# A change to a kernel

A Trainium2 kernel in raw Bass. Each change is traced through the code before it is run; then its result is given, and at the end why.

## The inputs

From the reference program:

~~~python
D_MODEL = 1024
BATCH = 1
SEQ = 1024
DEPTH = 2
DEC_BATCH = 8
DEC_SEQ = 8
PAST_LEN = 512
PAGE_SIZE = 128
N_MIXERS = 2
N_GDN = (DEPTH + 1) // 2
N_NSA = DEPTH // 2
GDN_HEADS = 8
GDN_DK = 128
GDN_DV = 128
GDN_CONV = 4
GDN_CHUNK = 64
GDN_QKV = GDN_HEADS * (2 * GDN_DK + GDN_DV)
GDN_IN = GDN_QKV + GDN_HEADS * GDN_DV + 2 * GDN_HEADS
NSA_HEADS = 16
NSA_KV_GROUPS = 2
NSA_HPG = NSA_HEADS // NSA_KV_GROUPS
NSA_DH = 64
NSA_KV_DIM = NSA_KV_GROUPS * NSA_DH
CMP_LEN = 32
CMP_STRIDE = 16
CMP_HID = 256
SEL_BLOCK = 64
SEL_TOP = 16
WINDOW = 512
Q_BLOCK = 128
NSA_IN = NSA_HEADS * NSA_DH + 6 * NSA_KV_DIM + 3 * NSA_HEADS
D_FF = ((-(-8 * D_MODEL // 3) + 255) // 256) * 256
RMS_EPS = 1e-6
L2_EPS = 1e-6
NEG_BIG = -1e30
kernel_name = 'hybrid_gdn_nsa_decoder_step'
~~~

The reference program's inputs, by name, type and shape:

~~~text
x_prompt: float32 [1, 1024, 1024]
x_sample: float32 [8, 8, 1024]
cache_nsa_kv: float32 [1, 40, 128, 4, 2, 64]
cache_nsa_win: float32 [1, 8, 512, 2, 2, 64]
state_gdn: float32 [1, 8, 8, 128, 128]
state_gdn_conv: float32 [1, 8, 3, 3072]
page_table: int32 [8, 4]
norm1_w: float32 [2, 1024]
norm2_w: float32 [2, 1024]
final_norm_w: float32 [1024]
gdn_w_in: float32 [1, 1024, 4112]
gdn_conv_w: float32 [1, 4, 3072]
gdn_A_log: float32 [1, 8]
gdn_dt_bias: float32 [1, 8]
gdn_norm_w: float32 [1, 128]
gdn_w_out: float32 [1, 1024, 1024]
nsa_w_in: float32 [1, 1024, 1840]
nsa_pe_k: float32 [1, 32, 64]
nsa_pe_v: float32 [1, 32, 64]
nsa_cmp_w1_k: float32 [1, 2048, 256]
nsa_cmp_w2_k: float32 [1, 256, 64]
nsa_cmp_w1_v: float32 [1, 2048, 256]
nsa_cmp_w2_v: float32 [1, 256, 64]
nsa_w_out: float32 [1, 1024, 1024]
ffn_w_in: float32 [2, 1024, 5632]
ffn_w_out: float32 [2, 2816, 1024]
~~~

## The kernel

This version passes the check below. Parts that the changes do not touch are left out, as marked.

~~~python
from contextlib import ExitStack
import numpy as np
import concourse.bass as bass
from concourse import mybir
F32 = mybir.dt.float32
I32 = mybir.dt.int32
ALU = mybir.AluOpType
ACT = mybir.ActivationFunctionType
AX = mybir.AxisListType
ds = bass.ds
P = 128
D = 1024
# ... lines 13 to 16 left out
NT = TP + NS
# ... lines 18 to 31 left out
CH = [(0, 363), (363, 363), (726, 362)]
LEVELS_C = (2, 4, 8, 16)
CONST = {}
def const_table():
# ... lines 36 to 45 left out
    add("ones", np.ones((P, P)))
    add("eps", np.full((P, 1), EPS))
    add("eps_dk", np.full((P, 1), EPS * P))
    add("one", np.ones((P, 1)))
# ... lines 50 to 109 left out
    c.ps = ctx.enter_context(nc.psum_tensor("ps", [P, 4096], F32))
# ... lines 111 to 114 left out
def const(c, name):
    o, w = CONST[name]
    return c.ct[:, o:o + w]
# ... lines 118 to 122 left out
def bank(c, b, n=1):
    return c.ps[:, 512 * b:512 * (b + n)]
def proj_acc(c, first):
    return [bank(c, first + b)[:, 0:n] for b, (_, n) in enumerate(CH)]
def proj_psum(c, slot):
    o = 1536 * slot
    return [c.ps[:, o + 512 * b:o + 512 * b + n] for b, (_, n) in enumerate(CH)]
def proj_parts(c, first):
    o = 512 * first
    two = c.ps[:, o:o + 1024].rearrange("p (b n) -> p b n", b=2)[:, :, 0:CH[1][1]]
    return [(0, CH[2][0], two), (CH[2][0], CH[2][1], c.ps[:, o + 1024:o + 1024 + CH[2][1]])]
# ... lines 134 to 145 left out
def mm_tile(pe, dst, w, rhs, nk):
    for (o, n), a in zip(CH, dst):
# ... lines 148 to 154 left out
SUB = HT // 2
# ... lines 156 to 162 left out
def square_sum(c, pe, p, half, b):
    for n in range(2):
        o = half * HT + n * SUB
        pe.matmul(bank(c, b + n)[:, 0:SUB], const(c, "ones"), p.ssq[:, o:o + SUB], start=True, stop=False)
        mm = pe.matmul(bank(c, b + n)[:, 0:SUB], const(c, "ones"), p.sq[:, o:o + SUB], start=False, stop=True)
    return mm
def root_of(c, act, p, half, b):
    o = half * HT
    return act.activation(p.sq[:, o:o + HT].rearrange("p (n t) -> p n t", n=2), bank(c, b, 2).rearrange("p (n t) -> p n t", n=2)[:, :, 0:SUB],
                          ACT.Sqrt, bias=const(c, "eps"), scale=1.0 / D)
# ... lines 173 to 179 left out
def mm_first(c, pe, p, tiles, normed, summed):
    for m, (dst, w, done) in enumerate(tiles):
        if m:
            square_sum(c, pe, p, 1, 6).then_inc(summed, 1)
        o, n = CH[0]
        for k in range(KD):
            pe.matmul(dst[0], w[:, k, :], c.xn[:, k, o:o + n], start=(k == 0), stop=(k == KD - 1))
    for dst, w, done in tiles:
        for (o, n), a in zip(CH[1:], dst[1:]):
# ... lines 189 to 221 left out
def out_stage(c, ow, src, npc, rhs, loaded, p, after=None, back=(), first_back=None, late_back=None, arrived=(), carried=None, kept=()):
# ... lines 223 to 226 left out
    lo, hi = slice(0, hk), slice(hk, 2 * hk)
# ... lines 228 to 235 left out
    def tokens(n, half):
        o = (n // PAIRS) * HT + half * SUB
        return slice(o, o + SUB)
# ... lines 239 to 242 left out
    with ExitStack() as ctx:
        pd, cp, u2, x11, x22a, x22b, x12, x21, t1, t2, t3, t4, s1, s2, s3, s4, pa, sqd, added, summed, root, inv = sems(
# ... lines 245 to 247 left out
        with nc.Block() as block:
# ... lines 249 to 297 left out
            def _(pe):
# ... lines 299 to 302 left out
                def step(n):
# ... lines 304 to 361 left out
                    if n == PAIRS + 1:
                        pe.wait_ge(added, added_by(PAIRS - 1, 2))
                        pe.wait_ge(sqd, 4 * PAIRS)
# ... lines 365 to 540 left out
            def _(act):
                if carried:
                    carried.scalar(act)
                for n in range(STEPS):
# ... lines 545 to 552 left out
                    act.activation(p.sq[:, tokens(n, 0)], x(n, 0, 0), ACT.Square).then_inc(sqd, 1)
# ... lines 554 to 557 left out
                    act.activation(p.sq[:, tokens(n, 1)], x(n, 1, 1), ACT.Square).then_inc(sqd, 1)
                    act.wait_ge(x12, n + 1)
                    act.wait_ge(added, added_by(n, 2) + 1)
                    act.activation(p.sq[:, tokens(n, 1)], x(n, 0, 1), ACT.Square).then_inc(sqd, 1)
                    act.wait_ge(x21, n + 1)
                    act.activation(p.sq[:, tokens(n, 0)], x(n, 1, 0), ACT.Square).then_inc(sqd, 1)
            @block.gpsimd
            def _(pool):
                def add_squares(n, which):
                    pool.wait_ge(sqd, 4 * n + which)
# ... lines 568 to 589 left out
def ffn_buffers(c):
# ... lines 591 to 603 left out
    W = HKF * P
# ... lines 605 to 627 left out
def ffn_places(c, f):
# ... lines 629 to 632 left out
    f.E = [f.hid3[:, k:k + 2, 0:512] for k in (20, 12)]
# ... lines 634 to 641 left out
def quad_weights(f):
    W, E = f.W, f.E
    r = [dict(gl=W[0], ul=W[1], uh=W[2], gh=E[0], s1=E[1], s2=W[3], s4=W[4]),
# ... lines 645 to 653 left out
def ffn_stages(c, layer, pre, before, which, after):
# ... lines 655 to 663 left out
    lo, hi = slice(0, HK), slice(HK, KD)
# ... lines 665 to 684 left out
    earlier = [max([m for m in range(q) if place[m] == place[q]], default=None) for q in range(NQ)]
# ... lines 686 to 695 left out
    with ExitStack() as ctx:
# ... lines 697 to 709 left out
        with nc.Block() as block:
            @block.sync
            def _(sp):
# ... lines 713 to 758 left out
                for j, (a, b) in enumerate(((0, 3), (3, 6), (6, 9), (9, 10))):
# ... lines 760 to 1006 left out
            def _(pool):
# ... lines 1008 to 1023 left out
                def sums(g, n):
# ... lines 1025 to 1091 left out
                sums(0, 1)
                for a in range(2):
                    part(a)
                for q in range(NQ):
                    g, j = divmod(q, OUTER)
                    if j == 2:
                        sums(g, 3)
                    if q + 1 < NQ:
                        inner_weights(q + 1)
                    if j == 0:
                        sums(g, 2)
                    elif j == 1 and g:
                        hidden(g - 1, True)
                    elif j == 3:
                        sums(g, 4)
                    elif j == 5:
                        hidden(g, False)
                    elif j == 6 and g + 1 < QUADS:
                        sums(g + 1, 1)
# ... lines 1111 to 1139 left out
BETA, NBETA, GCUM, TAIL, ETOT, LOGA = range(6)
NPAR = 6 * 9
CONV_STEP = 2
NLC = len(LEVELS_C)
NL = NLC + 2
S_LEVELS = (2, 4)
S_AT = (3, 4)
C = 32
STEPS = [("p1", 0), ("p1", 1), ("p2", 0), ("p2", 1)]
for _l in range(NL):
    STEPS.append(("P", _l))
    if _l in S_AT:
        STEPS.append(("sP", S_AT.index(_l)))
    STEPS.append(("Y", _l))
    STEPS += {0: [("s1",)], 1: [("s2",)], S_AT[0]: [("sY", 0)], S_AT[1]: [("sY", 1)]}.get(_l, [])
for _k in range(NC):
    STEPS += [("kS", _k)] * (_k > 0) + [("u", _k), ("dS", _k)]
    STEPS += {1: [("kss",)], 5: [("u2",)]}.get(_k, [])
# ... lines 1158 to 1169 stand in the diff
    return next(FILL[k] for k in (step, step[0]) if k in FILL)
def step_of(count):
    done = 0
    for n, s in enumerate(STEPS[:-1]):
        done += fill_count(s)
        if done >= count:
            return n
    return len(STEPS) - 1
def fill_through(*step):
    return sum(fill_count(s) for s in STEPS[:STEPS.index(step) + 1])
TAPS = [[fill_through("P", l) for l in (1, 2, 3, 4)],
        [fill_through("Y", 5)] * 2 + [fill_through("u", 0), fill_through("u", 1)],
        [fill_through("u", 3)] * 2 + [fill_through("u", 4), fill_through("u", 5)]]
class Turn:
    def __init__(self, parts, more):
        self.left = sorted(parts, key=lambda e: e[0]) if more else []
    def before(self, *step):
        while self.left and step_of(self.left[0][0]) <= STEPS.index(step):
# ... lines 1188 to 1192 left out
def gdn_stage(c):
# ... lines 1194 to 1196 left out
    rq = [take(c, NT) for _ in range(2)]
# ... lines 1198 to 1207 left out
    xtc, ltc, xtd, x64, sml = take(c, NC * C), take(c, NC * C), take(c, TP), take(c, NC * 2 * C), take(c, NS)
    assert c.at <= c.tail, c.at
    eg, gb, e2, lt, ml, x, xt, pp = [c.xTf[:, n * NT:(n + 1) * NT] for n in range(8)]
    xc, mlc = xt[:, 512:512 + NC * C], [ml[:, l * NC * C:(l + 1) * NC * C] for l in range(NLC)]
    ppc, pp64, pp32 = pp[:, 0:NC * C], pp[2 * C:, 256:256 + NC * 2 * C], pp[:, 768:768 + NC * C]
    oS, osq_ = x, xt
    by_batch = [xt[:, n * NB * C:(n + 1) * NB * C] for n in range(2)]
# ... lines 1215 to 1235 left out
    def tile_cols(t):
        return slice(t * P, t * P + (P if t < NC else NS))
# ... lines 1238 to 1246 left out
    PJ = 6
# ... lines 1248 to 1251 left out
    A, B, Dp, E0, E1, S = g0.X, g0.Y, g0.Z, g1.X, g1.Y, g1.Z
# ... lines 1253 to 1260 left out
    def ps(base, g, k, height=None, width=None):
# ... lines 1262 to 1270 left out
    def mask(name, g):
        m = const(c, name)[0:g.r, 0:g.r]
        return m.rearrange("p (o f) -> p o f", o=1).to_broadcast([g.r, g.n, g.r])
    def small(name, n=NC):
        return const(c, name).rearrange("p (o f) -> p o f", o=1).to_broadcast([P, n, C])
    def by_small(a):
        return a.rearrange("p (n f) -> p n f", f=C)
    def tile32(a, r, n):
        return a[r * C:(r + 1) * C, n * C:(n + 1) * C]
    def tiles32(a, r):
        return by_small(a[r * C:(r + 1) * C, :])
    def dense32(a, r, q):
        return a[r * C:(r + 1) * C, 0:TP].rearrange("p (n f) -> p n f", n=NC)[:, :, q * C:(q + 1) * C]
    def half64(q):
        return x64[q * C:(q + 1) * C, :].rearrange("p (n f) -> p n f", n=NC)[:, :, q * C:(q + 1) * C]
    def below64():
        return x64[C:2 * C, :].rearrange("p (n f) -> p n f", n=NC)[:, :, 0:C]
    def sview(a, lo, n):
# ... lines 1289 to 1294 stand in the diff
    p = Norm(2, take(c, NT), take(c, NT))
    bufs = [take(c, HK * P) for _ in range(12)]
    bufs = [bufs[n] for n in (0, 1, 2, 3, 4, 8, 9, 10, 11, 5, 6, 7)]
    assert c.at <= KF * NT
    first = [c.xnf[:, n * HK * SUB:(n + 1) * HK * SUB] for n in range(4)]
    c.at = QKV
    second = [take(c, HK * SUB)]
    c.at = c.W - 3 * HK * SUB
    second += [take(c, HK * SUB) for _ in range(3)]
    ow = OutWeights(c, HK, bufs, first + second, pu)
    w_out = io["gdn_w_out"][0].rearrange("(k p) f -> p k f", p=P)
    def out_w(m, half, buf):
        return [(buf, w_out[:, half * HK:(half + 1) * HK, m * P:(m + 1) * P])]
    AHEAD = 6
    rest = 4 * HK * SUB
    kept = [[c.xnf[:, rest + (2 * n + q) * SUB:rest + (2 * n + q + 1) * SUB] for q in range(2)] for n in range(AHEAD)]
    rest += 2 * AHEAD * SUB
    spare = [c.xnf[:, rest + n * HK * P:rest + (n + 1) * HK * P].rearrange("p (k f) -> p k f", k=HK) for n in range(2)]
# ... lines 1313 to 1323 left out
    def rows_bank(l):
        return bank(c, PJ + l % 2)
    with ExitStack() as ctx:
        names = ["parked", "states_loaded", "states_stored", "state_out", "rows_loaded"] + [f"w{j}_loaded" for j in range(2)]
        (parked, s0l, sns, sto, gl, *wl) = sems(nc, ctx, c, *names)
        (made, taken, hist, conv, sil, sqd, rooted, nconv, kq, vz, vt) = sems(
# ... lines 1330 to 1356 left out
        with nc.Block() as block:
            @block.sync
            def _(sp):
# ... lines 1360 to 1384 left out
                for j in range(2):
                    sp.wait_ge(made, TILE_END[j])
                    sp.dma_start(w[j], w_in[:, :, (j + 2) * D:(j + 2) * D + P]).then_inc(wl[j], 16)
                for j in range(2):
                    sp.wait_ge(made, TILE_END[j + 2])
                    sp.dma_start(w[j], w_in[:, :, j * D + P:j * D + 2 * P]).then_inc(wl[j], 16)
                def head(i, more, later):
                    def reload(j, o):
                        sp.wait_ge(made, i * UNITS_A_HEAD + (UNITS_A_HEAD + TILE_END[j]))
# ... lines 1394 to 1421 left out
                sp.wait_ge(made, HG * UNITS_A_HEAD)
# ... lines 1423 to 1445 left out
            def _(pe):
# ... lines 1447 to 1467 left out
                def gate_product(m, ks, tiles):
                    o, cnt = CH[m]
                    pe.wait_ge(gil, 48)
                    pe.wait_ge(xnd, tiles)
                    for k in ks:
                        mm = pe.matmul(bank(c, (6, 7, 5)[m])[0:16, 0:cnt], wba[:, k, :], c.xn[:, k, o:o + cnt],
# ... lines 1474 to 1489 left out
                def gate_sums():
# ... lines 1491 to 1495 left out
                    pe.matmul(bank(c, 1)[:, 128:192], const(c, "ones"), la, start=True, stop=True)
                    pe.matmul(bank(c, 1)[0:NS, 192:200], const(c, "same_s")[0:NS, :], las, start=True, stop=True).then_inc(pg, 1)
                def turn_gate_rows():
                    pe.wait_ge(step, 10)
                    for x_ in range(2):
                        mm = pe.transpose(bank(c, 4)[0:72, x_ * P:(x_ + 1) * P], by_head[:, x_ * 72:(x_ + 1) * 72], const(c, "ident"))
                    mm.then_inc(rtn, 1)
                def alone():
                    pe.nop(nofuse=True)
                def bank_free(n, u, peeled):
                    if not peeled:
                        pe.wait_ge(taken, n * UNITS_A_HEAD + u - 1)
                    elif u >= 2:
                        pe.wait_ge(taken, u - 1)
                def tile_products(n, j, units, peeled):
                    pe.wait_ge(wl[j % 2], n * 32 + 16 * (j // 2) + 16)
                    for m, u in units:
                        o, cnt = CH[m]
                        bank_free(n, u, peeled)
                        for k in range(KD):
                            mm = pe.matmul(unit_acc(u, m), w[j % 2][:, k, :], c.xn[:, k, o:o + cnt], start=(k == 0), stop=(k == KD - 1))
# ... lines 1517 to 1534 stand in the diff
                        low, mixed, _ = ahead_w[n % 2]
                        for q in range(2):
                            j = 2 * n + q
                            if q == 0:
                                pe.wait_ge(ahl[n % 2], 48 * (n // 2 + 1))
                                pe.wait_ge(yd, HG)
                            else:
                                pe.wait_ge(ahw, n + (2 if n < 2 else 3))
                            if j < 2:
                                pe.wait_ge(cev, NL - 1 + j)
                            else:
                                pe.wait_ge(ahk, j - 1)
                            for k in range(HK):
                                mm = pe.matmul(ahead_acc(j), (mixed if q else low)[:, k, :], (ahead_mixed[n // 4] if q else y_low(n, 0))[:, k, :],
                                               start=(k == 0), stop=(k == HK - 1))
                                if k == HK - 1:
                                    mm.then_inc(ahm, 1)
                                yield
                def head(i, more):
# ... lines 1554 to 1561 left out
                    for gi, g in enumerate(PAIR):
# ... lines 1563 to 1569 left out
                        alone()
# ... lines 1571 to 1577 left out
                    for gi, g in enumerate(PAIR):
# ... lines 1579 to 1582 left out
                        alone()
# ... lines 1584 to 1586 left out
                    for l in range(NL):
# ... lines 1588 to 1596 left out
                        alone()
# ... lines 1598 to 1605 left out
                        alone()
# ... lines 1607 to 1617 left out
                    alone()
# ... lines 1619 to 1622 left out
                    for hf in range(2):
                        r = slice(hf * C, (hf + 1) * C)
# ... lines 1625 to 1629 left out
                    for (o, n), a in zip(CH, proj_acc(c, 3)):
                        mm = pe.matmul(a, const(c, "ones"), osq_[:, o:o + n], start=True, stop=True)
                    mm.then_inc(oss, 1)
                def p_products(l):
                    out = bank(c, 1)
                    for n in range(NC):
# ... lines 1636 to 1638 left out
                        elif l == NLC:
                            for r in (0, 2):
                                o = n * P + (r + 1) * C
                                mm = pe.matmul(tile32(out, r + 1, n), lt[r * C:(r + 1) * C, o:o + C], tile32(xc, r, n), start=True, stop=True)
                        else:
                            mm = pe.matmul(out[2 * C:, n * 2 * C:(n + 1) * 2 * C], lt[0:2 * C, n * P + 2 * C:(n + 1) * P],
                                           x64[0:2 * C, n * 2 * C:(n + 1) * 2 * C], start=True, stop=True)
                    mm.then_inc(pr, 1)
                def y_products(l):
# ... lines 1648 to 1651 left out
                    for n in range(NC):
# ... lines 1653 to 1658 left out
                        else:
                            mm = pe.matmul(out[0:2 * C, n * 2 * C:(n + 1) * 2 * C], pp64[:, n * 2 * C:(n + 1) * 2 * C],
                                           xtd[2 * C:, n * P + 2 * C:(n + 1) * P], start=True, stop=True)
                    mm.then_inc(yr, 1)
                def turn_conv_group(l):
                    if l == 0:
                        pe.wait_ge(nconv, 3 * HG)
                        pe.wait_ge(taken, HG * UNITS_A_HEAD)
# ... lines 1667 to 1672 left out
                def sample_turned(i, fill):
                    fill("s1")
                    pe.wait_ge(zfree, i * 2 + 2)
                    alone()
                    pe.transpose(ps(gs.Z, gs, 0, width=P), blk(kT, gs, 0, P), const(c, "ident"))
                    pe.transpose(ps(gs.Y, gs, 0, width=P), blk(vT, gs, 0, P), const(c, "ident")).then_inc(s1, 1)
                def sample_products(i, fill):
# ... lines 1680 to 1682 left out
                    alone()
                    pe.matmul(ps(gs.Z, gs, 0), blk(kT, gs, 0, P), blk(kT, gs, 0, P), start=True, stop=True)
                    pe.matmul(ps(gs.Y, gs, 0), blk(kT, gs, 0, P), blk(qT, gs, 0, P), start=True, stop=True).then_inc(s2, 1)
                def sample_p(i, l, fill):
# ... lines 1687 to 1693 left out
                    alone()
                    pe.matmul(ps(gs.Z, gs, 0), sml[0:NS, :] if l else blk(ml, gs, 0), blk(x, gs, 0), start=True, stop=True).then_inc(spr, 1)
                def sample_y(i, l, fill):
                    fill("sY", l)
                    pe.wait_ge(spsr, i * 2 + l + 1)
                    alone()
                    a, b = (xt, pp) if l == 0 else (pp, xt)
                    pe.matmul(ps(gs.Y, gs, 0), blk(a, gs, 0), blk(b, gs, 0), start=True, stop=True).then_inc(syr, 1)
                def recurrence(i, fill):
                    for k in range(NC):
# ... lines 1704 to 1724 left out
                        if k == 1:
# ... lines 1726 to 1728 left out
                            alone()
                            for j in range(4):
                                for q in range(2):
                                    for hf in range(2):
                                        b, o = 4 * hf + j, (2 * q + hf) * C
                                        mm = pe.matmul(c.ps[o:o + C, S:S + P], by_batch[q][:, b * C:(b + 1) * C], s0[:, b * P:(b + 1) * P],
                                                       start=(j == 0), stop=(j == 3), skip_group_check=True)
                            mm.then_inc(kss, 1)
                        elif k == 5:
# ... lines 1738 to 1740 left out
                            alone()
                            pe.matmul(c.ps[0:NS, S:S + P], blk(xt, gs, 0), tok(bv, gs, 0), start=True, stop=True).then_inc(u2, 1)
                pe.wait_ge(early, 16)
                for n, t in enumerate(order):
# ... lines 1745 to 1757 left out
                pe.matmul(bank(c, 4)[:, 480:496], const(c, "ones")[0:1, :], row[0:1, :], start=True, stop=True)
                pe.wait_ge(gcp, 2)
                first = stream(0, True)
                for units, then in ((1, turn_gates), (1, gate_sums), (1, turn_gate_rows)):
                    for _ in range(units * UNIT):
# ... lines 1763 to 1770 left out
            def _(act):
# ... lines 1772 to 1777 left out
                def tile_root(n, t):
# ... lines 1779 to 1782 left out
                    act.activation(rts[0:h, t:t + 1], ssum[0:h, t:t + 1], ACT.Sqrt, bias=const(c, "eps")[0:h, :], scale=1.0 / D).then_inc(rtd, 1)
# ... lines 1784 to 1786 left out
                def gate_logs():
# ... lines 1788 to 1790 left out
                    act.activation(t2, t2, ACT.Exp, scale=-1.0).then_inc(a1g, 1)
                    act.wait_ge(a1g, 3)
                    act.activation(t2, t2, ACT.Ln, bias=const(c, "one")).then_inc(a1g, 1)
# ... lines 1794 to 1797 left out
                def take_unit(n, j, m, peeled):
                    u = 3 * j + m if j < 3 else U_Z[m]
                    act.wait_ge(made, n * UNITS_A_HEAD + u + 1)
                    o, cnt = CH[m]
                    acc = unit_acc(u, m)
                    if j == 3:
                        act.activation(nxt[3][:, o:o + cnt], acc, ACT.Copy).then_inc(taken, 1)
# ... lines 1805 to 1809 left out
                    elif m == 0 and not peeled:
                        act.wait_ge(conv, n * 3 - j)
                        act.wait_ge(nconv, n * 3 - j)
                    if m < 2:
                        act.activation(into[:, 3 + o:3 + o + cnt], acc, ACT.Copy).then_inc(taken, 1)
                        return
                    act.activation(into[:, 3 + o:3 + TP], acc[:, 0:TP - o], ACT.Copy)
                    act.activation(sview(into, 3, TS), acc[:, TP - o:].rearrange("p (b t) -> p b t", b=NB), ACT.Copy).then_inc(taken, 1)
                def silu(n, j):
                    act.wait_ge(conv, n * 3 + j + 1)
                    act.activation(nxt[j], nxt[j], ACT.Silu).then_inc(sil, 1)
                def values(n, peeled):
                    act.wait_ge(conv, n * 3 + 3)
                    if not peeled:
                        act.wait_ge(s1, n)
                    act.activation(vT, nxt[2], ACT.Silu).then_inc(vt, 1)
                    if not peeled:
                        act.activation(warm, const(c, "eps"), ACT.Ln)
                def squares(n, j, peeled):
                    act.wait_ge(sil, n * 2 + j + 1)
                    if not peeled:
                        act.wait_ge(kq, n * 2)
                    act.activation(rq[j], nxt[j], ACT.Square).then_inc(sqd, 1)
                def gate(n):
# ... lines 1834 to 1847 stand in the diff
                    act.activation(kept[j // 2][j % 2], ahead_acc(j), ACT.Copy).then_inc(ahk, 1)
                def decays(n):
                    act.wait_ge(gl, n * 32 + 32)
                    act.wait_ge(e2d, n + 1)
                    act.activation(e2, e2, ACT.Exp).then_inc(e2r, 1)
                    act.wait_ge(pc, n + 1)
                    act.activation(eg, gb, ACT.Exp).then_inc(egr, 1)
                def head(i, more):
                    n = i + 1
                    events = [(E[m], lambda j=j, m=m: take_unit(n, j, m, False)) for j, E in ((0, E_Q), (1, E_K), (2, E_V), (3, E_Z)) for m in range(3)]
# ... lines 1858 to 1864 stand in the diff
                    turn = Turn(events, True)
                    for gi, g in enumerate(PAIR):
                        turn.before("p1", gi)
                        act.wait_ge(p1, i * 2 + gi + 1)
                        for k in range(g.n):
                            mm = act.activation(tok(kt, g, k), ps(g.Z, g, k, width=P), ACT.Copy, scale=par(TAIL, g.c0 + k, g.r))
                        mm.then_inc(a1, 1)
                    act.wait_ge(ltr, i * 2 + 2)
                    for r in range(4):
                        mm = act.activation(tiles32(ltc, r), dense32(lt, r, r), ACT.Copy)
                    mm.then_inc(lce, 1)
                    for l in range(NL):
                        turn.before("P", l)
                        if l == NLC:
                            act.wait_ge(xr, i * NL + l)
                            for q in range(2):
                                mm = act.activation(half64(q), tiles32(xc, q), ACT.Copy)
                            mm.then_inc(x64d, 1)
                        act.wait_ge(pr, i * NL + l + 1)
                        if l < NLC:
                            act.activation(ppc, bank(c, 1)[:, 0:NC * C], ACT.Copy).then_inc(psr, 1)
                        elif l == NLC:
                            for r in (1, 3):
                                mm = act.activation(pp32[r * C:(r + 1) * C, :], bank(c, 1)[r * C:(r + 1) * C, 0:NC * C], ACT.Copy, scale=-1.0)
                            mm.then_inc(psr, 1)
                        else:
                            act.activation(pp64, bank(c, 1)[2 * C:, :], ACT.Copy, scale=-1.0).then_inc(psr, 1)
# ... lines 1892 to 1898 left out
                        if l == 0:
                            turn.before("s1")
                            act.wait_ge(s1, i + 1)
                            act.activation(tok(kt, gs, 0), ps(gs.Z, gs, 0, width=P), ACT.Copy, scale=par(TAIL, 8, NS)).then_inc(sa1, 1)
# ... lines 1903 to 1933 left out
                    for o, cnt, acc in proj_parts(c, 3):
                        act.activation(like(pp[:, o:o + cnt], acc), acc, ACT.Ln, bias=const(c, "eps"), scale=1.0 / P).then_inc(ort, 1)
                    act.wait_ge(ort, i * 3 + 3)
                    act.activation(pp, pp, ACT.Exp, scale=-0.5).then_inc(ort, 1)
                act.wait_ge(early, 16)
                act.activation(junk1, const(c, "eps"), ACT.Sqrt)
                for n, t in enumerate(order):
                    tile_root(n, t)
                    keep_half(n, t)
                for m in range(3):
                    act.wait_ge(gpr, m + 1)
                    act.activation(gate_in[:, CH[m][0]:CH[m][0] + CH[m][1]], bank(c, (6, 7, 5)[m])[0:16, 0:CH[m][1]], ACT.Copy).then_inc(gcp, 1)
                for j in range(3):
                    for m in range(3):
                        take_unit(0, j, m, True)
                        if (j, m) == (0, 0):
                            gate_logs()
                        elif (j, m) == (0, 2):
                            gate_exps()
                for j in range(2):
                    silu(0, j)
                    squares(0, j, True)
# ... lines 1956 to 1964 stand in the diff
                decays(0)
                act.wait_ge(z, 5)
                with act.Fori(0, HG - 1) as i:
                    head(i, True)
                head(HG - 1, False)
            @block.vector
            def _(dve):
                dve.sem_inc(sn2, 1)
                dve.sem_inc(yd, 1)
                def keep_vectors():
                    dve.wait_ge(vtr, 1)
                    dve.tensor_copy(c.normw[:, 0:41], bank(c, 7)[:, 0:41])
                    dve.tensor_copy(c.convw[:, :], bank(c, 7)[:, 64:160]).then_inc(vk, 1)
                def invert_tile(n, t):
                    h = height(t)
                    dve.wait_ge(rtd, n + 1)
                    dve.reciprocal(inv9[0:h, t:t + 1], rts[0:h, t:t + 1]).then_inc(ivd, 1)
                def keep_half(n, t):
# ... lines 1983 to 2038 left out
                def conv_tap(n, j, t, settle, first=False):
# ... lines 2040 to 2043 left out
                    if t == 0:
                        dve.wait_ge(hist, n * 3 + j + 1)
                        dve.wait_ge(taken, n * UNITS_A_HEAD + 3 * j + 3)
# ... lines 2047 to 2057 left out
                def normed(n, j):
                    dve.wait_ge(rooted, n * 2 + 2 - j)
                    dve.tensor_tensor((qT, kT)[j], nxt[j], rq[j], ALU.mult).then_inc(kq, 1)
# ... lines 2061 to 2070 left out
                def first_products(n, settle):
                    for gi, g in enumerate(PAIR):
# ... lines 2073 to 2079 left out
                def head(i, more):
# ... lines 2081 to 2090 left out
                    for gi, g in enumerate(PAIR):
# ... lines 2092 to 2094 left out
                    def update(l):
# ... lines 2096 to 2098 left out
                        if l < NLC:
                            settle(dve.tensor_tensor(xc, xc, bank(c, 4)[:, 0:NC * C], ALU.subtract))
                            dve.transpose(xtc, xc).then_inc(xr, 1)
                            dve.wait_ge(xr, i * NL + l + 1)
                        elif l == NLC:
                            dve.tensor_copy(below64(), tiles32(bank(c, 4)[:, 0:NC * C], 1)).then_inc(xr, 1)
                            for r in (2, 0):
                                ins = dve.tensor_copy(dense32(xtd, r, r + 1), tiles32(bank(c, 4)[:, 0:NC * C], r))
                            ins.then_inc(z32, 1)
                        else:
                            dve.tensor_copy(xtd[0:2 * C, :].rearrange("p (n f) -> p n f", n=NC)[:, :, 2 * C:],
                                            bank(c, 4)[0:2 * C, :].rearrange("p (n f) -> p n f", n=NC)).then_inc(xr, 1)
                    def scale(g, up):
# ... lines 2112 to 2114 left out
                    for l in range(NL):
                        turn.before("Y", l)
                        update(l)
                        if l == 0:
# ... lines 2119 to 2124 left out
                            scale(g0, scaled)
# ... lines 2126 to 2136 left out
                        elif l == 2:
                            scale(g1, scaled)
                        elif l in S_AT:
# ... lines 2140 to 2147 left out
                            if l == S_AT[1]:
                                scale(gs, sscaled)
# ... lines 2150 to 2201 left out
                for n, t in enumerate(order):
# ... lines 2203 to 2226 left out
            def _(pool):
# ... lines 2228 to 2235 left out
                def conv_edges(n, j, peeled):
# ... lines 2237 to 2240 left out
                    elif not peeled:
# ... lines 2242 to 2245 left out
                    pool.wait_ge(taken, n * UNITS_A_HEAD + 3 * j + 3)
# ... lines 2247 to 2249 left out
                def head(i, more):
                    turn = Turn([(E[2], lambda j=j: conv_edges(i + 1, j, False)) for j, E in ((0, E_Q), (1, E_K), (2, E_V))], more)
                    if not more:
                        pool.wait_ge(made, HG * UNITS_A_HEAD)
# ... lines 2254 to 2257 left out
                    for l, a in enumerate(mlc):
# ... lines 2259 to 2266 left out
                    for n, r in enumerate((2, 3, 0, 1)):
# ... lines 2268 to 2274 left out
                    for a, t in zip(by_batch, (kT, qT)):
                        for hf in range(2):
                            o = TP + hf * C
                            pool.tensor_tensor(a[:, hf * 4 * C:(hf + 1) * 4 * C].rearrange("p (b t) -> p b t", b=4),
                                               t[:, o:o + C].rearrange("p (o t) -> p o t", o=1).to_broadcast([P, 4, C]),
# ... lines 2280 to 2304 left out
def final_stage(c, before):
# ... lines 2306 to 2309 left out
    with ExitStack() as ctx:
        tr, ev, st_, normed, summed, root, inv = sems(nc, ctx, c, "turned", "evacuated", "rows_stored", "normed", "squares_summed", "rooted",
                                                      "inverted")
        with nc.Block() as block:
            @block.tensor
            def _(pe):
                square_sum(c, pe, before, 1, 6).then_inc(summed, 1)
                for n, (t, k) in enumerate(jobs):
# ... lines 2318 to 2327 left out
            def _(act):
                act.wait_ge(summed, 1)
                root_of(c, act, before, 1, 6).then_inc(root, 1)
                for n, (t, k) in enumerate(jobs):
# ... lines 2332 to 2378 left out
def nsa_project(c, a, pre, before):
# ... lines 2380 to 2398 left out
    lo, hi = slice(0, HK), slice(HK, KD)
# ... lines 2400 to 2410 left out
    def scale(n):
# ... lines 2412 to 2418 left out
    with ExitStack() as ctx:
# ... lines 2420 to 2422 left out
        pw0, pw1, wmix, mm, av, dv, gm, gd, tr, kv, ka, gk, gst, st = sems(
            nc, ctx, c, "pair_w0_loaded", "pair_w1_loaded", "weights_mixed", "product_done", "scalar_done", "vector_done", "gates_multiplied",
            "gates_done", "turned", "rows_kept_vector", "rows_kept_scalar", "gates_kept", "gates_parked", "rows_stored")
        mmd, free, pw = (mm0, mm1), (free0, free1), (pw0, pw1)
        with nc.Block() as block:
            @block.sync
            def _(sp):
                def load(n):
                    for x, tile in enumerate(pairs[n]):
# ... lines 2432 to 2461 left out
            def _(pe):
# ... lines 2463 to 2466 left out
                for m, b in enumerate((6, 7, 0)):
                    if m == 2:
                        pe.wait_ge(free[0], 2)
                    o, n = CH[m]
# ... lines 2471 to 2501 left out
                for n, (t, k0) in enumerate(turns):
# ... lines 2503 to 2525 left out
            def _(act):
                act.wait_ge(summed, 1)
                root_of(c, act, before, 1, 6).then_inc(root, 1)
                for m, b in enumerate((6, 7, 0)):
                    o, n = CH[m]
                    act.wait_ge(gm, m + 1)
                    act.activation(gT[:, o:o + n], bank(c, b)[0:48, 0:n], ACT.Sigmoid).then_inc(gd, 1)
                def part(n, x):
# ... lines 2534 to 2536 left out
                    act.activation(p1[x], acc(x, 0), ACT.Copy, scale=scale(n)).then_inc(av, 1)
                    act.wait_ge(mm, n * 14 + 7 * x + 5)
                    act.activation(into(pairs[n][0], 0, x), acc(x, 0), ACT.Copy, scale=scale(n)).then_inc(av, 1)
# ... lines 2540 to 2542 left out
                for n, (t, k0) in enumerate(turns):
# ... lines 2544 to 2554 left out
            def _(dve):
# ... lines 2556 to 2568 left out
                def part(n, x):
                    def plus(out, more, b):
                        return dve.scalar_tensor_tensor(out=out, in0=acc(x, b), scalar=scale(n), in1=more, op0=ALU.mult, op1=ALU.add)
# ... lines 2572 to 2588 left out
                for n, (t, k0) in enumerate(turns):
# ... lines 2590 to 2608 left out
def compress_stage(c, a):
# ... lines 2610 to 2619 left out
    bias = take(c, 4)
# ... lines 2621 to 2627 left out
    with ExitStack() as ctx:
# ... lines 2629 to 2634 left out
        with nc.Block() as block:
# ... lines 2636 to 2645 left out
            def _(sp):
                for kind, name in enumerate("kv"):
# ... lines 2648 to 2664 left out
            def _(pe):
# ... lines 2666 to 2713 left out
                for n in range(9):
                    m, o = (NCMP, 0) if n == 0 else (NCMPS, 64 + 32 * (n - 1))
                    for g in range(2):
                        r = slice(g * DH, g * DH + m) if n == 0 else slice(0, m)
# ... lines 2718 to 2722 left out
            def _(dve):
# ... lines 2724 to 2739 left out
                def keep_bias(kind):
# ... lines 2741 to 2743 left out
                    for n in range(4):
                        ins = dve.tensor_copy(bias[:, n:n + 1], bank(c, n)[:, NW:NW + 1])
# ... lines 2746 to 2760 left out
            def _(act):
                fetch_pages(act, 0, (2, 3, 4), pgl)
                fetch_pages(act, 1, (2, 3, 4), pgl)
                for kind in range(2):
# ... lines 2765 to 2767 left out
                    for n in range(4):
                        ins = act.activation(hid[:, n, :], bank(c, n)[:, 0:NW], ACT.Silu, bias=bias[:, n:n + 1])
# ... lines 2770 to 2790 left out
def prompt_attention(c, a, samples):
# ... lines 2792 to 2803 left out
    step_of_c = {t: k for k, (t, kind, i) in enumerate(steps) if kind == "c"}
# ... lines 2805 to 2844 left out
    taken = {"v": 0, "a": 0}
    by_order = []
    nring = 0
    for k in range(NK):
        for x in range(len(groups(k))):
# ... lines 2850 to 2852 left out
            taken[keeper[k, x]] += 1
            kept_count[k, x] = taken[keeper[k, x]]
# ... lines 2855 to 2861 left out
    with ExitStack() as ctx:
# ... lines 2863 to 2868 left out
        with nc.Block() as block:
            @block.sync
            def _(sp):
# ... lines 2872 to 2876 left out
                for b in range(NB):
                    for n, k in enumerate((3, 5)):
# ... lines 2879 to 2882 left out
            def _(pe):
# ... lines 2884 to 2889 left out
                def scores(k):
                    t, kind, i = steps[k]
                    if kind == "c":
# ... lines 2893 to 2898 left out
                        for i in range(QT):
                            for g in range(2):
                                r = slice(g * DH, (g + 1) * DH)
# ... lines 2902 to 2916 left out
                    for o in range(0, n * P, 512):
                        m = min(512, n * P - o)
                        masked = o + m == n * P or (kind == "w" and i >= 4)
                        for g in range(2):
                            r = slice(g * DH, (g + 1) * DH)
# ... lines 2922 to 2930 left out
                def turns_of(k):
# ... lines 2932 to 2937 left out
                    for x, gr in enumerate(groups(k)):
                        if order[k, x] >= 3:
                            group_kept(*by_order[order[k, x] - 3])
                        for m, (n, g) in enumerate(gr):
# ... lines 2942 to 2946 left out
                def products_of(k):
# ... lines 2948 to 2954 left out
                    for x, gr in enumerate(groups(k)):
                        group_kept(k, x)
                        pe.nop(nofuse=True)
                        for m, (n, g) in enumerate(gr):
                            f = slice(g * DH, (g + 1) * DH)
# ... lines 2960 to 2972 left out
            def _(dve):
# ... lines 2974 to 3007 left out
                def keep(k):
                    for x, gr in enumerate(groups(k)):
# ... lines 3010 to 3036 left out
            def _(act):
                def exps(k):
                    t, kind, i = steps[k]
                    for g in range(2):
# ... lines 3041 to 3044 left out
                        else:
                            n = count(k) * P
                            act.activation(buf(k, g)[:, 0:n], scores_at(k, g)[:, 0:n], ACT.Exp, bias=nmax[slot(k)][:, g:g + 1],
                                           accum_out=rsum[slot(k)][:, g:g + 1]).then_inc(ex[g], 1)
                def keep(k):
                    for x, gr in enumerate(groups(k)):
# ... lines 3051 to 3094 left out
def sample_attention(c, a, first_weights, samples):
# ... lines 3096 to 3114 left out
    with ExitStack() as ctx:
# ... lines 3116 to 3119 left out
        with nc.Block() as block:
# ... lines 3121 to 3142 left out
            def _(pe):
# ... lines 3144 to 3153 left out
                def scores(b):
# ... lines 3155 to 3160 left out
                    for n, o in enumerate((S0, W0)):
                        for g in range(2):
                            r = slice(g * DH, (g + 1) * DH)
                            pe.matmul(c.ps[r, o:o + PAST], q[r, :], kT[r, n * PAST:(n + 1) * PAST], start=True, stop=True)
                    for g in range(2):
                        r = slice(g * DH, (g + 1) * DH)
# ... lines 3167 to 3170 left out
                def turn(b, x):
                    for m, (kind, n, col, w) in enumerate(GR[x]):
                        mm = pe.transpose(bank(c, 5 + x % 2)[0:w, m * P:(m + 1) * P], pb[b % 2][:, col:col + w], const(c, "ident"))
                    mm.then_inc(tr, 1)
                def products(b, x):
                    for m, (kind, n, col, w) in enumerate(GR[x]):
                        br = "csw".index(kind)
                        for g in range(2):
                            r = slice(g * DH, (g + 1) * DH)
# ... lines 3180 to 3224 left out
            def _(dve):
# ... lines 3226 to 3235 left out
                def maxima(b):
# ... lines 3237 to 3240 left out
                    for br, (o, _, n) in enumerate(RANGE):
# ... lines 3242 to 3298 left out
            def _(act):
# ... lines 3300 to 3304 left out
                def exps(b):
# ... lines 3306 to 3310 left out
                    for br, (o, d, w) in enumerate(RANGE):
                        ins = act.activation(pb[n][:, d:d + w], c.ps[:, o:o + w], ACT.Exp, bias=nmax[n][:, br:br + 1],
                                             accum_out=rsum[n][:, br:br + 1])
                    ins.then_inc(ex, 1)
                def keep_last(b):
# ... lines 3316 to 3318 left out
                    for m, (_, _, _, w) in enumerate(GR[2]):
# ... lines 3320 to 3372 left out
def kernel(**inputs):
    import concourse.bacc as _bacc
    from concourse.bass_utils import run_bass_kernel_spmd as _run
# ... lines 3376 to 3384 left out
    for i, shape in enumerate(_OUTS):
# ... lines 3386 to 3389 left out
~~~

## The check

Each version is built for the chip and then run in the instruction-level simulator with its race detector on. The run must end, and the outputs must be finite and agree with the reference within bounds. A version can fail by a data race, a semaphore race, a deadlock, NaN or inf, wrong values, a read of memory that it has not written, or a refusal by the build. The simulator fills memory that was never written with NaN and refuses most reads of bytes that still belong to an earlier tile. The race detector takes semaphore waits and drains, with what follows from them, as order. Queue order serves between TensorE's matmuls and transposes, except in the row-tile case below; on another engine it does not order a compute instruction's write after an earlier compute instruction's read, whatever the distance. It also counts as data races, when nothing orders them, two engines on one PSUM bank and 32-partition quadrant, reads included; two matmuls from different row tiles of one tiling mode into one bank and quadrant; and two Pool instructions in which different Q7 cores both read or both write the same 16 partitions, the cores being counted from each operand's start partition. A wait on an engine's compute instruction covers its earlier compute instructions. Most reads of SBUF or PSUM bytes last written under another tensor's name are refused, padding included.

## Change 1, to the kernel above

~~~diff
--- before.py
+++ after.py
@@ -1158,12 +1158,11 @@
 STEPS += [("o2",), ("o2s",), ("oss",)]
 UNIT = KD
 E_Q, E_K, E_V = [[(3 * j + m + 1) * UNIT for m in range(3)] for j in range(3)]
-E_SQ = [E_V[2] + 2 * UNIT + m + 1 for m in range(3)]
-E_SK = [E_SQ[2] + m + 1 for m in range(3)]
-E_Z = [E_V[2] + UNIT, E_V[2] + 2 * UNIT, E_SK[2] + UNIT]
-U_Z, U_SQ, U_SK = (9, 10, 17), 11, 14
-UNITS_A_HEAD = 18
-TILE_END = (3, 6, 9, 18)
+E_S = [E_V[2] + 2 * UNIT + m + 1 for m in range(4)]
+E_Z = [E_V[2] + UNIT, E_V[2] + 2 * UNIT, E_S[3] + UNIT]
+U_Z, U_S = (9, 10, 15), 11
+UNITS_A_HEAD = 16
+TILE_END = (3, 6, 9, 16)
 FILL = {"p1": 6, "p2": 5, "P": 2, "Y": 2, "sP": 1, "sY": 1, "s1": 1, "s2": 1, "kS": 2, "u": 1, "dS": 2,
         "kss": 2, "u2": 2, "o2": 2, "o2s": 2, "oss": 0, ("P", 0): 6}
 def fill_count(step):
@@ -1289,6 +1288,8 @@
         return a[:, 3 + TP:].rearrange("p (b t) -> p b t", b=NB)[:, :, lo:lo + n]
     def unit_acc(u, m):
         return c.ps[:, 512 * (PJ + u % 2):512 * (PJ + u % 2) + CH[m][1]]
+    def sum_acc(u):
+        return bank(c, PJ + u % 2)[:, 0:SUB]
     conv_rows = c.work[:, 0:QKV]
     c.at = (HG + 6) * NT
     pu = take(c, SUB)
@@ -1517,18 +1518,22 @@
                             if k == KD - 1:
                                 mm.then_inc(made, 1)
                             yield
-                def square_sums(n, j, u, peeled):
-                    pe.wait_ge(sqd, n * 2 + j + 1)
-                    for m, (o, cnt) in enumerate(CH):
+                def square_sums(n, u, peeled):
+                    pe.wait_ge(sqd, n * 2 + 2)
+                    for m in range(4):
+                        o, cnt = m * SUB, SUB
                         bank_free(n, u + m, peeled)
-                        pe.matmul(unit_acc(u + m, m), const(c, "ones"), rq[j][:, o:o + cnt], start=True, stop=True).then_inc(made, 1)
+                        alone()
+                        for j in range(2):
+                            r = slice(j * 2 * C, (j + 1) * 2 * C)
+                            mm = pe.matmul(sum_acc(u + m)[r, :], const(c, "ones")[:, r], rq[j][:, o:o + cnt], start=True, stop=True)
+                        mm.then_inc(made, 1)
                         yield
                 def stream(n, peeled):
                     for j in range(3):
                         yield from tile_products(n, j, [(m, 3 * j + m) for m in range(3)], peeled)
                     yield from tile_products(n, 3, [(m, U_Z[m]) for m in range(2)], peeled)
-                    yield from square_sums(n, 0, U_SQ, peeled)
-                    yield from square_sums(n, 1, U_SK, peeled)
+                    yield from square_sums(n, U_S, peeled)
                     yield from tile_products(n, 3, [(2, U_Z[2])], peeled)
                 def out_ahead():
                     for n in range(AHEAD):
@@ -1834,14 +1839,18 @@
                     act.wait_ge(yd, n + 1)
                     act.wait_ge(taken, n * UNITS_A_HEAD + UNITS_A_HEAD)
                     act.activation(zT, nxt[3], ACT.Silu).then_inc(vz, 1)
-                def log(n, j, m):
-                    u = (U_SQ, U_SK)[j] + m
+                def logs(n, m):
+                    u = U_S + m
                     act.wait_ge(made, n * UNITS_A_HEAD + u + 1)
-                    o, cnt = CH[m]
-                    act.activation(rq[j][:, o:o + cnt], unit_acc(u, m), ACT.Ln, bias=const(c, "eps_dk" if j == 0 else "eps"),
-                                   scale=float(P) if j == 0 else 1.0).then_inc(taken, 1)
+                    o, cnt = m * SUB, SUB
+                    for j in range(2):
+                        sums = sum_acc(u)[j * 2 * C:(j + 1) * 2 * C, :]
+                        for r in (slice(0, 2 * C), slice(2 * C, P)):
+                            ins = act.activation(rq[j][r, o:o + cnt], sums, ACT.Ln, bias=const(c, "eps_dk" if j == 0 else "eps")[r, :],
+                                                 scale=float(P) if j == 0 else 1.0)
+                    ins.then_inc(taken, 1)
                 def root(n, j):
-                    act.wait_ge(taken, n * UNITS_A_HEAD + (U_SQ, U_SK)[j] + 3)
+                    act.wait_ge(taken, n * UNITS_A_HEAD + U_S + 4)
                     act.activation(rq[j], rq[j], ACT.Exp, scale=-0.5).then_inc(rooted, 1)
                 def keep_ahead(j):
                     act.wait_ge(ahm, j + 1)
@@ -1858,7 +1867,7 @@
                     events += [(E_V[0] + 4, lambda: gate(i)), (E_V[0] + 6, lambda: silu(n, 0)), (E_V[1], lambda: silu(n, 1)),
                                (E_V[1] + 1, lambda: squares(n, 0, False)), (E_V[1] + 2, lambda: squares(n, 1, False)),
                                (fill_through("u", 5) + 1, lambda: values(n, False))]
-                    events += [(E[m], lambda j=j, m=m: log(n, j, m)) for j, E in ((0, E_SQ), (1, E_SK)) for m in range(3)]
+                    events += [(E_S[m], lambda m=m: logs(n, m)) for m in range(4)]
                     events += [(fill_through("u", 7) + 1, lambda: root(n, 1)), (fill_through("dS", 7) + 1, lambda: root(n, 0))]
                     if not more:
                         events = [(AHEAD_FROM + HK * (j + 1), lambda j=j: keep_ahead(j)) for j in range(2 * AHEAD)]
@@ -1956,9 +1965,8 @@
                 values(0, True)
                 for m in range(2):
                     take_unit(0, 3, m, True)
-                for j in range(2):
-                    for m in range(3):
-                        log(0, j, m)
+                for m in range(4):
+                    logs(0, m)
                 for j in (1, 0):
                     root(0, j)
                 take_unit(0, 3, 2, True)
~~~

### Trace

1. The hunks, in order.
 - Constants: E_SQ/E_SK (six events) become E_S (four). U_Z becomes (9,10,15), U_S=11, UNITS_A_HEAD goes 18→16, TILE_END ends in 16.
 - `sum_acc(u)` is a new view of bank 6+u%2, columns 0:SUB.
 - `square_sums` now makes four units, each with two 64-column matmuls into partitions 0-63 (j=0) and 64-127 (j=1), with one `made`.
 - `stream` calls it once.
 - `logs` has four activations per unit and one `taken`; `root` waits for U_S+4.
 - The events and the peeled prologue follow.

2. Shapes. CH sums to 363+363+362=1088, so NT=1088. `SUB = HT // 2`, and `square_sum` uses `half * HT + n * SUB` over two halves, so HT=544 and SUB=272. Four blocks cover 0, 272, 544, 816, ending at 1088. No column of `rq[j]` is missed or taken twice. 272 fp32 are 1088 bytes, inside one 2 KiB bank.

3. Do the matmuls hold the right sums? The stationary operand is `const(c,"ones")[:, r]`, [128,64]; the moving one is `rq[j][:, o:o+272]`. Every output row is the full 128-partition sum. j=0 fills rows 0-63 and j=1 rows 64-127, both starting at a legal column tile (0, 64). Both use K=128, so the row tile is the same. `start=True` of j=1 clears only quadrants 2-3, by the zero-region rule on the Trainium skill's page about PSUM, and nothing accumulates anyway. The sums are right.

4. Does one `made` on the j=1 matmul cover j=0? The Trainium skill's TensorE page states that matmuls start and end in program order, so it does.

5. `logs`: for j, `sums` is PSUM partitions 64j..64j+63. Outputs are `rq[j][0:64]` and `rq[j][64:128]`. Two of the four activations shift partitions: j=0, r=64:128 reads 0-63 and writes 64-127; j=1, r=0:64 does the reverse. Counts are 64 in, 64 out, 64 bias rows, with starts of 0 or 64. Is a shifted operand legal? Operands carry their own start address with one channel count. The two-input quadrant trouble is described for VectorE with two SBUF inputs; here the tensor input is in PSUM and the engine is ScalarE. The bias is constant over partitions, so either reading of it gives eps_dk or eps. Output is fp32 in SBUF. Scale stays P for j=0 and 1 for j=1. The values match the old ones; no printed rule refuses the form, though no printed line of the old code is seen to shift in this way.

6. In-place hazard. Unit m reads columns m*272.. of both rq buffers; `logs(n,m)` writes exactly those columns after `made` reaches 16n+12+m. Later sums read other columns. Before the sums, PE waits `sqd >= 2n+2`, which both `squares` have given. So the reads and writes of rq are ordered in both directions.

7. Bank reuse. Units alternate banks by parity: 10→6, 11→7, 12→6, 13→7, 14→6, 15→7, next head 0→6. 16 is even, so parity carries over. `bank_free(n,u)` waits 16n+u-1, so unit u-2 is taken. Unit 11 waits for unit 9 (z0); unit 13 for logs(0); unit 15 for logs(2), which had bank 7; next unit 0 waits 16(n+1)-1, i.e. unit 14 in bank 6. The single `taken` sits on the fourth activation, and a wait on it covers the earlier three. No PE write meets a ScalarE read in one bank.

8. Order of units against order of takes. Stream: 0-8, 9, 10, 11-14, 15. Peeled ScalarE: nine takes, silu and squares, values, z0, z1, logs(0..3), roots, z2. `root` needs taken 15: units 0..14, all before it on its own queue. z2 waits made 16. PE unit 15 needs taken 14, reached at logs(2). No cycle in the prologue.

9. Steady head. E_V[2]=72; E_Z=80, 88, 100; E_S=89,90,91,92. Cumulative fill: p1/p2 22, Y0 30, s1 31, Y1 35, s2 36, Y2 40, sY0 46, sY1 52, Y5 56, dS1 64, kss 66, dS2 71, dS3 76, dS4 81, dS5 86, u2 88, kS6 90, u6 91, dS6 93, kS7 95, u7 96, dS7 98, o2 100, o2s 102. Item 91 waits taken +12 (logs(0), event 89), 92 waits +13 (logs(1), 90), and 93 waits +14 (logs(2), 91). The old items 91-93 waited for the same counts with logs at the same events. The old extra items 94 and 95 lose their bank waits.

10. Roots come at 97 and 99, after the logs at 92, so `wait taken 16n+15` is fed by earlier instructions. Take of z2 is at 100, after root(0) at 99, in step o2 where PE's item 100 also lies. Could ScalarE block at o2 before PE can fill? PE's o2 fill needs only taken +14, long given. The printed helpers call `fill` ahead of the step's wait; the o2 body itself is left out.

11. The stream is now 88+4+8=100 items where the fill total is 102; formerly it was exactly 102. Does `fill` survive an exhausted generator? Its definition is left out. The last head uses `out_ahead`, 6·2·4=48 items, starting at AHEAD_FROM, so the helper already serves a stream of another length. It cannot be settled on printed lines.

12. Weights. w[1] is read by z until unit 15, so made 16n+16; the reload waits i·16+16+TILE_END[j]. The prologue waits TILE_END[2]=9 and TILE_END[3]=16. w[0] (tile 2) ends at unit 8, count 9. Both reloads come after the last read.

13. Other waits by index: `gate` waits 16n+16; conv edges wait 16n+3j+3, units 0-8 unchanged; `taken, HG * UNITS_A_HEAD` and `made, HG * UNITS_A_HEAD` scale with the constant. take_unit(3,2) uses U_Z[2]=15 on both sides. Removed names E_SQ, E_SK, U_SQ and U_SK do not appear in printed lines after the change.

14. nxt[3] is written slightly earlier for z2 (o2 rather than o2s). Its reader `gate(i)` runs at E_V[0]+4=60, before z0 at 80 already writes that buffer, so the move adds no new neighbour. `alone()` adds only a nop after the waits.

15. Weighing. No fault is found on printed lines. The riskiest new access is the partition-shifted ScalarE read of `sum_acc(u)` into the other half of rq; order is closed by `act.wait_ge(made, n * UNITS_A_HEAD + u + 1)` and by `bank_free`. What remains is legality of the shift and the two missing fill items, both improbable as failures. The forecast is a pass.

Verdict before the run: it passes the check (chance of passing: 83 in 100).

### Result

The version passed the check. It also gave the right result on a Trainium2 chip.

## Why change 1 passed

A near version failed with a data race:

~~~text
PsumBankConflict: PSUM bank conflict (core 0): Activation READ(ps) and the earlier PE WRITE(ps) both use PSUM bank 6, partitions 0-31, and nothing orders them: the earlier instruction is PE instruction #255 and engine Activation is only synchronized with PE instructions through #249.
Prior Instruction I-563 :  PE Matmult out=[dt.float32@ps_set+3072:[[4096, 128], [1, 363]]] in=[dt.float32@xn_set+5440:[[8704, 128], [1, 363]], dt.float32@work_set+640:[[32900, 128], [1, 128]]] start_tensor_calc=False stop_tensor_calc=False tile_size=(128, 128) tile_position=(0, 0) 
[cut]
~~~

From that version to this one (the hunks that bear on the fault; 5 others are left out):

~~~diff
--- before.py
+++ after.py
@@ -1159,9 +1159,9 @@
 UNIT = KD
 E_Q, E_K, E_V = [[(3 * j + m + 1) * UNIT for m in range(3)] for j in range(3)]
-E_S = [E_V[2] + 2 * UNIT + m + 1 for m in range(3)]
-E_Z = [E_V[2] + UNIT, E_V[2] + 2 * UNIT, E_S[2] + UNIT]
-U_Z, U_S = (9, 10, 14), 11
-UNITS_A_HEAD = 15
-TILE_END = (3, 6, 9, 15)
+E_S = [E_V[2] + 2 * UNIT + m + 1 for m in range(4)]
+E_Z = [E_V[2] + UNIT, E_V[2] + 2 * UNIT, E_S[3] + UNIT]
+U_Z, U_S = (9, 10, 15), 11
+UNITS_A_HEAD = 16
+TILE_END = (3, 6, 9, 16)
 FILL = {"p1": 6, "p2": 5, "P": 2, "Y": 2, "sP": 1, "sY": 1, "s1": 1, "s2": 1, "kS": 2, "u": 1, "dS": 2,
         "kss": 2, "u2": 2, "o2": 2, "o2s": 2, "oss": 0, ("P", 0): 6}
@@ -1519,10 +1521,11 @@
                 def square_sums(n, u, peeled):
                     pe.wait_ge(sqd, n * 2 + 2)
-                    for m, (o, cnt) in enumerate(CH):
+                    for m in range(4):
+                        o, cnt = m * SUB, SUB
                         bank_free(n, u + m, peeled)
                         alone()
                         for j in range(2):
                             r = slice(j * 2 * C, (j + 1) * 2 * C)
-                            mm = pe.matmul(unit_acc(u + m, m)[r, :], const(c, "ones")[:, r], rq[j][:, o:o + cnt], start=True, stop=True)
+                            mm = pe.matmul(sum_acc(u + m)[r, :], const(c, "ones")[:, r], rq[j][:, o:o + cnt], start=True, stop=True)
                         mm.then_inc(made, 1)
                         yield
~~~

The tightest place is the wrap from one head to the next. `unit_acc` and `sum_acc` pick the bank by `u % 2` with u counted inside the head, while `bank_free` waits only for `n * UNITS_A_HEAD + u - 1`, which leaves the immediately preceding unit untaken. That is safe only if neighbouring units use different banks, so the units per head must be even. With `UNITS_A_HEAD = 16`, the last unit is 15 in bank 7. Unit 0 of the next head uses bank 6 and waits for `taken` 16n+15, which covers unit 14, the last user of bank 6.

The near version had 15 units. Unit 14 (the last z part) and the next unit 0 both used bank 6, yet unit 0 waited only for 15n+14, so units 0 to 13. The message fits. The PE write is at ps+3072 = 512·6, 363 columns wide, and its moving operand at 5440 = 5·1088 makes it k=5 of a part m=0. Likely it is head 1's unit 0 against ScalarE's take of unit 14, with ScalarE ordered only through #249. Splitting the sums into four parts of 272 columns instead of three restores the even count.

The bank and quadrant conflict rule comes from the message and the Trainium skill's PSUM page; the parity need comes from the code.

The trace in hindsight. Step 7 decided it: "16 is even, so parity carries over", with the wait on 16(n+1)-1 covering unit 14 in bank 6. That is the condition the near version broke. The recounts of the fill totals (100 items against 102), events 89 to 92, and `root`'s wait on +15 hold. The result settles step 5's doubt, the ScalarE activations that read 64 PSUM partitions and write the other 64: the build, the simulator and the chip accepted them. It also settles step 11, where `fill` is left out and an exhausted stream could not be followed, and step 10, whose o2 body is left out. Step 15 ranked the partition shift as riskiest, though the wrap of the banks was the place where the near version failed.

To carry over. When a change alters the number of units per iteration in a two-bank rotation indexed inside the iteration, check that the last unit and the next iteration's first fall in different banks, or that the wait reaches the last unit.
